# A change to a kernel

A Trainium2 kernel in raw Bass. Each change is traced through the code before it is run; then its result is given, and at the end why.

## The inputs

From the reference program:

~~~python
D_MODEL = 1024
BATCH = 1
SEQ = 256
DEPTH = 1
DEC_BATCH = 1
DEC_SEQ = 64
PAST_LEN = 128
CHUNK = 64
GLA_HEADS = 4
GLA_DK = D_MODEL // 2 // GLA_HEADS
GLA_DV = D_MODEL // GLA_HEADS
GLA_RANK = 16
GLA_GATE_NORM = 16.0
GLA_NORM_EPS = 1e-5
RWKV_HEAD = 64
RWKV_DIM = D_MODEL
RWKV_HEADS = RWKV_DIM // RWKV_HEAD
RWKV_W_RANK = 64
RWKV_A_RANK = 64
RWKV_G_RANK = 128
RWKV_GN_EPS = 64e-5
SSM_INNER = 2 * D_MODEL
SSM_HEADDIM = 64
SSM_HEADS = SSM_INNER // SSM_HEADDIM
SSM_GROUPS = 4
SSM_STATE = 128
SSM_CONV = 4
SSM_CONV_DIM = SSM_INNER + 2 * SSM_GROUPS * SSM_STATE
SSM_NORM_EPS = 1e-5
N_EXPERTS = 64
TOP_K = 8
N_EXPERT_GROUPS = 8
TOPK_GROUPS = 4
D_EXPERT = D_MODEL // 4
D_SHARED = D_EXPERT
ROUTED_SCALE = 2.5
MOE_BLOCK = 256
DN_ALPHA = (2.0 * DEPTH) ** 0.25
DN_BETA = (8.0 * DEPTH) ** -0.25
LN_EPS = 1e-5
N_GATE = 3 * D_MODEL
GLA_PROJ = 2 * GLA_HEADS * GLA_DK + 2 * GLA_HEADS * GLA_DV + GLA_RANK
SSM_PROJ = SSM_INNER + SSM_CONV_DIM + SSM_HEADS
~~~

The reference program's inputs, by name, type and shape:

~~~text
x_prompt: float32 [1, 256, 1024]
x_sample: float32 [1, 64, 1024]
state_gla: float32 [1, 1, 4, 128, 256]
state_rwkv: float32 [1, 1, 16, 64, 64]
state_rwkv_shift: float32 [1, 1, 1, 3328]
state_ssm: float32 [1, 1, 32, 64, 128]
state_ssm_conv: float32 [1, 1, 3, 3072]
ln_in_g: float32 [1024]
ln_in_b: float32 [1024]
w_in: float32 [1, 1024, 14640]
gla_wa2: float32 [1, 16, 512]
gla_ba: float32 [1, 512]
gla_norm_g: float32 [1, 256]
gla_wo: float32 [1, 1024, 1024]
rwkv_mu: float32 [1, 3328]
rwkv_w0: float32 [1, 1024]
rwkv_w2: float32 [1, 64, 1024]
rwkv_a0: float32 [1, 1024]
rwkv_a2: float32 [1, 64, 1024]
rwkv_g2: float32 [1, 128, 1024]
rwkv_k_k: float32 [1, 1024]
rwkv_k_a: float32 [1, 1024]
rwkv_r_k: float32 [1, 16, 64]
rwkv_ln_g: float32 [1, 1024]
rwkv_ln_b: float32 [1, 1024]
rwkv_wo: float32 [1, 1024, 1024]
ssm_conv_w: float32 [1, 4, 3072]
ssm_conv_b: float32 [1, 3072]
ssm_dt_bias: float32 [1, 32]
ssm_a_log: float32 [1, 32]
ssm_d: float32 [1, 32]
ssm_norm_g: float32 [1, 2048]
ssm_wo: float32 [1, 2048, 1024]
w_out: float32 [1, 1024, 1024]
ln1_g: float32 [1, 1024]
ln1_b: float32 [1, 1024]
w_router: float32 [1, 1024, 64]
router_bias: float32 [1, 64]
exp_w1: float32 [1, 64, 1024, 256]
exp_w3: float32 [1, 64, 1024, 256]
exp_w2: float32 [1, 64, 256, 1024]
sh_w1: float32 [1, 1024, 256]
sh_w3: float32 [1, 1024, 256]
sh_w2: float32 [1, 256, 1024]
ln2_g: float32 [1, 1024]
ln2_b: float32 [1, 1024]
~~~

## The kernel

This version passes the check below. Parts that the changes do not touch are left out, as marked.

~~~python
import concourse.bass as bass
from concourse import mybir
from contextlib import ExitStack
FP32 = mybir.dt.float32
I32 = mybir.dt.int32
ALU = mybir.AluOpType
ACT = mybir.ActivationFunctionType
AX = mybir.AxisListType
D = 1024
KT = D // 128
NTOK = 320
TT3 = 3
L = 64
NCH = NTOK // L
NPC = NCH - 1
HIST = 3
CW = HIST + L
T_RW = 0
T_MISC = 26
T_XBC = 27
# ... lines 21 to 23 left out
NT = 115
RING = 4
PRE = 28
HEAD_R, FILL = 4, 8
HEAD_S, FILL_S = 4, 4
HEAD_G, FILL_G = 3, 4
N_RW = PRE + HEAD_R
# ... lines 31 to 35 left out
V_MU, V_W0, V_A0, V_KK, V_KA, V_RK, V_LNG, V_LNB = 0, 26, 34, 42, 50, 58, 66, 74
V_BA, V_GNG, V_CW, V_CB, V_SNG, V_DSK, V_DTB, V_ALOG, V_TOK8 = 82, 86, 88, 184, 208, 224, 240, 241, 242
NV = 245
C_ID, C_ONE, C_BLK, C_M2, C_ML, C_E, C_RST, C_LH, C_PM, C_SEL, C_TRI, C_IOTA = (
    0, 128, 256, 384, 512, 576, 640, 1152, 1280, 1296, 1328, 1456)
NC = 1456 + NTOK
# ... lines 42 to 50 left out
SLOTS = NTOK * TOPK
# ... lines 52 to 54 left out
def hybrid_layer(nc, io):
    ctx = ExitStack()
    with ctx:
        sems = {}
        def sem(name):
            if name not in sems:
                sems[name] = ctx.enter_context(nc.semaphore(name))
            return sems[name]
        ut = nc.dram_tensor("projected", (NT, 128, NCH, CW), FP32, kind="Internal").ap()
        slots = nc.dram_tensor("expert_rows", (SLOTS, D), FP32, kind="Internal").ap()
# ... lines 65 to 67 left out
        CON = sb("constants", NC)
        VEC = sb("feature_vectors", NV)
        HISTS = sb("history", NT, 2, HIST)
        H0 = sb("h0", TT3, D)
        H0T = sb("h0T", KT, NTOK)
        REGION = sb("region", 53100 - (NC + NV + NT * 6 + TT3 * D + KT * NTOK))
        ID, ONE, BLK = (CON[:, c:c + 128] for c in (C_ID, C_ONE, C_BLK))
        M2, ML, E = CON[:, C_M2:C_M2 + 128], CON[:, C_ML:C_ML + 64], CON[:, C_E:C_E + 64]
# ... lines 76 to 82 left out
        def take(*shape):
            n = size(shape)
            v = REGION[:, at[0]:at[0] + n]
            at[0] += n
            return shaped(v, *shape)
# ... lines 88 to 93 left out
        def vec(a, n, w):
            return VEC[:, a:a + n].unsqueeze(2).to_broadcast([128, n, w])
# ... lines 96 to 104 left out
            v = PS[:, b:b + k, :].rearrange("p b n -> p (b n)")
            return shaped(v, *shape)
        WR = take(RING, KT, 128)
# ... lines 108 to 114 stand in the diff
        BIN, KIN, BTOK, KTOK, TT = (take(8, L) for _ in range(5))
        VS, XS, SAS, SS = (take(8, L) for _ in range(4))
# ... lines 117 to 123 stand in the diff
        LORA, G2 = (OT[:, 16:].rearrange("p a b -> p (a b)")[:, k * D:k * D + D] for k in range(2))
        at[0] = mixer_base
        XC, UM, UZ = take(24, L), take(L), take(16, L)
        XS_, XD = take(16, L), take(16, L)
        XDT, XET = take(16, L), take(16, L)
        BT2, CT, BTM, CBM = take(4, 2, L), take(4, L), take(4, 128), take(4, L)
        T1, AB, LB, DT, AC, SELL = take(L), take(L), take(L), take(L), take(L), take(32)
        DAL, NA = take(80), take(1)
        DTS, ACS, ALS, EL = DAL[:, 0:16], DAL[:, 16:32], DAL[:, 32:48], DAL[:, 48:80]
        RD, SEG, EBC, YO, YC, SN = take(16, L), take(16, L), take(16, L), take(16, L), take(16, L), take(2048)
        RG = take(4, L)
        assert at[0] <= REGION.shape[1], at[0]
        at[0] = mixer_base
        UG, UA, WA2 = take(24, L), take(L), take(512)
        T4, AB4, LB4, CS4, EG, EI, EE, QD, KI, KE, SCT, RG4 = (take(4, L) for _ in range(12))
        VT, KET, SG, O8, SQO, RR = take(8, 128), take(4, 128), take(4, 256), take(8, L), take(8, L), take(8, L)
        mixer_end = at[0]
        at[0] = mixer_base
        GT = take(24, NCH, L)
        GTF = GT.rearrange("p t c w -> p t (c w)")
        slot = [[REGION[:, (2 * r + i) * 6144:(2 * r + i) * 6144 + 6144] for i in range(2)] for r in range(3)]
        W13 = [[v[:, 0:4096] for v in pair] for pair in slot]
        W2 = [[v[:, 4096:6144] for v in pair] for pair in slot]
        ROWS = [shaped(REGION[:, (24576 if k < 3 else 0) + k % 3 * 4096:][:, 0:4096], 4, D) for k in range(6)]
        assert mixer_base + 24 * NTOK <= mixer_end
        at[0] = mixer_end
        MG, MTMP, WOUT = take(8, NTOK), take(2, NTOK), take(KT, D)
        assert at[0] <= 36864
        at[0] = 36864
        OH, XE, Y, ACC = take(2, 3, 128), take(KT, 128), take(2, D), take(3, D)
        PLACE, INFO, SIL, GA = take(3, NE), take(3, 2 * NE), take(256), take(2)
        TKI, BN2, MV2, RS2, NM2 = take(2), take(3, 2, 6), take(3, 2), take(3), take(3)
        CNT, FLAGW = take(1), take(1)
        BN1, MV1, RS1 = BN2, MV2, RS2
        assert at[0] <= REGION.shape[1], at[0]
        LN1 = Y
        at[0] = 36864
        WRT, RB, SCO, CHO, TIE3 = take(KT, NE), take(NE), take(3, NE), take(3, NE), take(3, NE)
        SBI, TIE, TIE2, TRK, GTE, CTOT = (take(NE) for _ in range(6))
        TOP, GSC, GM = take(NG, 8), take(8), take(8)
# ... lines 164 to 187 left out
            e.wait_ge(sem("flag"), 1)
            return e.value_load(FLAG[0:1, 0:1], min_val=0, max_val=1)
        LNB = shaped(REGION[:, mixer_base:mixer_base + 2 * D], 2, D)
# ... lines 191 to 197 stand in the diff
            e.drain().then_inc(sem("phase_over"), 1)
            e.wait_ge(sem("phase_over"), ENG * k)
        @block.sync
        def _(sp):
            x = io['x'].rearrange("t p d -> p t d")
            sp.dma_start(H0[:, 0, :], x[:, 0, :]).then_inc(sem("x_first"), 16)
            for k in range(2):
                sp.dma_start(LNB[:, k, :], io['lnv'][k:k + 1, :].to_broadcast([128, D])).then_inc(sem("ln_in"), 16)
            sp.dma_start(H0[:, 1:, :], x[:, 1:, :]).then_inc(sem("x_rest"), 16)
            sp.dma_start(CON[:, :], io['consts']).then_inc(sem("consts_in"), 16)
            def weights(m, i, first=False):
# ... lines 209 to 211 left out
                sp.dma_start(WR[:, i, :, :], io['w_in'][n, :, :, :]).then_inc(sem(f"weights_in{i}"), 16)
            for i in range(RING):
                weights(0, i, first=True)
            sp.dma_start(VEC[:, :], io['vecs']).then_inc(sem("vectors_in"), 16)
            sp.dma_start(HISTS[:, :, :, :], io['hist']).then_inc(sem("vectors_in"), 16)
            for k in range(2):
                sp.dma_start(LORA[64 * k:64 * k + 64], io['small_w'][64 * k:64 * k + 64, k * D:k * D + D]
                             ).then_inc(sem("small_w_in"), 16)
            sp.dma_start(G2, io['small_w'][:, 2 * D:3 * D]).then_inc(sem("small_w_in"), 16)
            with sp.Fori(1, PRE // RING) as m:
                for i in range(RING):
                    weights(m, i)
            for n in range(PRE, N_RW):
                weights(n // RING, n % RING)
# ... lines 226 to 233 stand in the diff
            def state_out(s):
# ... lines 235 to 253 stand in the diff
            state_out(0)
            sp.dma_start(SS, io['st_rwkv']).then_inc(sem("state_in"), 16)
            fill_weights(NPC, range(RING, FILL))
            def conv_rows(c):
                if c > 0:
                    sp.wait_ge(sem("ss_bcs"), c + 1)
                sp.dma_start(XC, ut[T_XBC:T_XBC + 24, :, c, HIST:CW].rearrange("t p w -> p t w")).then_inc(sem("conv_in"), 16)
            def dt_rows(c):
                sp.wait_ge(sem("rows_free"), c + 1)
# ... lines 263 to 277 stand in the diff
            for n in range(N_S0 + HEAD_S // 2, N_SSM):
                weights(n // RING, n % RING)
            for i in range(RING):
                sp.wait_ge(sem(f"store_done{i}"), 16 * (N_S0 // RING + 1))
            def z_rows(c):
                sp.wait_ge(sem("ss_z_free"), c + 1)
                sp.dma_start(UZ, ut[T_Z:T_Z + 16, :, c, HIST:CW].rearrange("t p w -> p t w")).then_inc(sem("ss_z_in"), 16)
# ... lines 285 to 287 left out
            def ssm_out(s):
                sp.wait_ge(sem("ss_state"), (NPC if s == 0 else NCH) + 1)
                sp.dma_start(io['out_ssm'][s], SN).then_inc(sem("state_out"), 16)
                sp.wait_ge(sem("state_out"), 32 + 16 * (s + 1))
            for c in range(NCH):
                z_rows(c)
                ssm_weights(c)
                if c < NPC:
                    conv_rows(c + 1)
                    dt_rows(c + 1)
            ssm_out(0)
            sp.dma_start(SN, io['st_ssm']).then_inc(sem("state_in"), 16)
# ... lines 300 to 303 left out
            sp.dma_start(WA2, io['small_w'][:, 3 * D:3 * D + 512]).then_inc(sem("small_w_in"), 16)
            for i in range(RING):
                sp.wait_ge(sem(f"store_done{i}"), 16 * ((N_G0 + RING - 1 - i) // RING + 1))
            def gla(c):
                sp.wait_ge(sem("rows_free"), c + (NCH + 2))
                sp.dma_start(UA, ut[T_MISC, :, c, HIST:CW]).then_inc(sem("rows_in"), 16)
                sp.wait_ge(sem("gate_silu"), c + NCH)
                sp.dma_start(UG, ut[T_GLA:T_GLA + 24, :, c, HIST:CW].rearrange("t p w -> p t w")).then_inc(sem("rows_in"), 16)
                for f in range(FILL_G if c is not NPC else 0):
                    weights(c * (FILL_G // RING) + (N_GLA + f) // RING, (N_GLA + f) % RING)
            def gla_out(s):
                sp.wait_ge(sem("gl_state"), (NPC if s == 0 else NCH) + 1)
                sp.dma_start(io['out_gla'][s], SG).then_inc(sem("state_out"), 16)
# ... lines 317 to 320 left out
            def mixer_weights(d, q, done):
                sp.wait_ge(sem("tile_done"), done)
                sp.dma_start(WR[:, q, :, :], io['wo'][d, q, :, :, :]).then_inc(sem(f"weights_in{q}"), 16)
            mixer_weights(0, 0, NT)
            gla_out(0)
            sp.dma_start(SG, io['st_gla']).then_inc(sem("state_in"), 16)
# ... lines 327 to 330 left out
            sp.dma_start(WOUT, io['w_out']).then_inc(sem("w_out_in"), 16)
            for k in range(2):
                sp.dma_start(LN1[:, k, :], io['lnv'][2 + k:3 + k, :].to_broadcast([128, D])).then_inc(sem("ln_in"), 16)
            gla_out(1)
            sp.wait_ge(sem("phase_over"), ENG * 4)
            for i in range(RING):
                sp.wait_ge(sem(f"store_done{i}"), 16 * ((NT + RING - 1 - i) // RING + 1))
            def gates(d, p):
                for g in range(3):
                    sp.dma_start(GT[:, 8 * g + d, :, :], ut[T_GATE + 8 * g + d, :, :, HIST:CW]).then_inc(sem(f"gates_in{p}"), 16)
# ... lines 341 to 359 left out
            sp.dma_start(WRT, io['w_router']).then_inc(sem("router_in"), 16)
            sp.dma_start(RB, io['router_bias'].to_broadcast([128, NE])).then_inc(sem("router_in"), 16)
            sp.wait_ge(sem("merged"), 8)
            sp.dma_start(slot[1][1], io['moe_w'][NE, :, :]).then_inc(sem("shared_in"), 16)
            def up_weights(e, r, i):
                sp.dma_start(W13[r][i], io['moe_w'][e, :, 0:4096]).then_inc(sem(f"weights_in{r}"), 16)
            def down_weights(e, r, i):
                sp.dma_start(W2[r][i], io['moe_w'][e, :, 4096:6144]).then_inc(sem(DOWN_IN[r]), 16)
# ... lines 368 to 374 left out
            for k in range(2):
                sp.dma_start(LN2[:, k, :], io['lnv'][4 + k:5 + k, :].to_broadcast([128, D])).then_inc(sem("ln_in"), 16)
# ... lines 377 to 384 left out
            def rows_in(k):
                t, w = k // 2, 128 if k < 4 else 64
                rows = slots[t * 1024:t * 1024 + w * 8, :].rearrange("(p k) d -> p k d", k=8)
                sp.dma_start(ROWS[k][0:w], rows[:, k % 2 * 4:k % 2 * 4 + 4, :]).then_inc(sem(f"rows_in{k}"), 16)
# ... lines 389 to 394 left out
            rows = slots[2048:SLOTS, :].rearrange("(p k) d -> p k d", k=8)
            for h in range(2):
                sp.dma_start(head(ROWS[4], h), rows[:, 4 * h:4 * h + 4, :]).then_inc(sem("halves_in"), 16)
# ... lines 398 to 411 left out
            for t in range(TT3):
# ... lines 413 to 417 left out
                sp.dma_start(io['out_y'][t, 0:w], ACC[0:w, t, :]).then_inc(sem("y_out"), 16)
            sp.wait_ge(sem("y_out"), 16 * TT3)
        @block.tensor
        def _(pe):
            mm, turned = nc.tensor.matmul, nc.tensor.transpose
            def project(m, i):
                n = m * RING + i
                pe.wait_ge(sem(f"weights_in{i}"), (m + 1) * 16)
                pe.wait_ge(sem("tile_moved"), n + 1)
# ... lines 427 to 429 left out
            pe.wait_ge(sem("consts_in"), 16)
# ... lines 431 to 437 left out
            with pe.Fori(0, PRE // RING) as m:
# ... lines 439 to 442 left out
            full = dict(start=True, stop=True)
            def heads(out, lhs, rhs, **kw):
                for j in range(8):
                    for h in range(2):
                        last = mm(head(out(j), h), head(lhs(j), h), head(rhs(j), h), **kw)
                return last
# ... lines 449 to 455 left out
            def front_lora(c):
                pe.wait_ge(sem("rw_low"), c + 1)
                for j in range(8):
                    for q in range(2):
                        for h in range(2):
                            o = j * 128 + 64 * (h ^ q)
                            last = mm(head(b[2 + h][:, j], h ^ q), LORA[64 * h:64 * h + 64, o:o + 64], head(LOW, h), **full)
                last.then_inc(sem("rw_pre"), 1)
                pe.wait_ge(sem("rw_sq"), c + 1)
                mm(bank(5), BLK, SQ.rearrange("p a b -> p (a b)"), **full).then_inc(sem("rw_pre"), 1)
            def front_bonus(c):
# ... lines 467 to 474 stand in the diff
                one = c + 1
                fill(0)
                if c == 0:
                    fill(1)
                    pe.wait_ge(sem("rw_ssc"), 1)
                    values(0)
                    front_bonus(0)
                pe.wait_ge(sem("rw_ops"), one)
                w = banks(0, 2, 8, 2, L)
                for u, lhs in ((w, BIN), (banks(2, 2, 8, 2, L), KIN)):
                    heads(lambda j: u[:, j], lambda j: lhs[:, j], lambda j: AR[:, j], **full).then_inc(sem("rw_scores"), 1)
# ... lines 486 to 488 left out
                heads(lambda j: b[4][:, j], lambda j: SB[:, j, 0], lambda j: E, **full).then_inc(sem("rw_scores"), 1)
                pe.wait_ge(sem("rw_masked"), c * 2 + 2)
                heads(lambda j: b[2][:, j], lambda j: BIN[:, j], lambda j: E, **full)
                heads(lambda j: b[3][:, j], lambda j: KIN[:, j], lambda j: E, **full).then_inc(sem("rw_bktok"), 1)
                for r in range(6):
# ... lines 494 to 496 left out
                    elif r < 5:
                        pe.wait_ge(sem("rw_lva"), c * 4 + r)
                    if r < 5:
                        heads(lambda j: b[4][:, j], lambda j: PTT[:, j, 0], lambda j: PSK[:, r % 2, j],
                              **full).then_inc(sem("rw_power"), 1)
                    pe.wait_ge(sem("rw_lv"), c * 6 + (r + 1))
                    cols = slice(0, 1) if r == 0 else slice(0, 2) if r < 4 else slice(1, 2)
                    heads(lambda j: w[:, j, cols], lambda j: PSK[:, r % 2, j], lambda j: PTT[:, j, cols],
                          **full).then_inc(sem("rw_inverse"), 1)
# ... lines 506 to 509 left out
                    if r == 0:
                        pe.wait_ge(sem("rw_tok"), one)
                        if ahead:
                            front_lora(c + 1)
                    if r == 3:
                        if ahead:
                            pe.wait_ge(sem("rw_ssc"), c + 2)
                        for j in range(8):
                            for q in range(2):
                                o = j * 128 + 64 * q
                                last = mm(head(b[5][:, j], q), G2[:, o:o + 64], GSL, **full)
# ... lines 521 to 526 left out
                heads_onto(lambda j: b[5][:, j], lambda j: AR[:, j, 0], lambda j: SS[:, j], False, True
                           ).then_inc(sem("rw_solved"), 1)
                pe.wait_ge(sem("rw_tt"), one)
                heads_onto(lambda j: b[0][:, j], lambda j: SS[:, j], lambda j: AR[:, j, 1], True, False)
                heads_onto(lambda j: b[0][:, j], lambda j: VS[:, j], lambda j: SK[:, j, 1], False, False)
                pe.wait_ge(sem("rw_copied"), c * 4 + 1)
                heads(lambda j: b[4][:, j], lambda j: TT[:, j], lambda j: XS[:, j], **full).then_inc(sem("rw_solved"), 1)
# ... lines 534 to 540 left out
                if ahead:
# ... lines 542 to 544 left out
                mm(bank(3), BLK, YS.rearrange("p a b -> p (a b)"), **full).then_inc(sem("rw_solved"), 1)
                if ahead:
                    values(c + 1)
                pe.wait_ge(sem("rw_copied"), c * 4 + 4)
# ... lines 549 to 555 stand in the diff
            for n in range(N_S0, N_S0 + HEAD_S // 2):
                project(n // RING, n % RING)
            meet(pe, 2)
            def ssm(c):
# ... lines 560 to 564 left out
                for h in range(2):
                    for k, lhs, rhs in ((0, DT, SEL), (1, AC, SEL), (2, ONE[:, 0:64], SELL)):
                        mm(head(PS, h)[:, 2, 16 * k:16 * k + 16], lhs, rhs[:, h:32:2], **full)
                mm(PS[:, 2, 48:80], ONE, SELL, **full)
                for k in range(2):
                    last = mm(bank(3 + k, 8, L), LH, RD[:, 8 * k:8 * k + 8, :], **full)
# ... lines 571 to 574 left out
                for j in range(16):
                    for h in range(2):
                        last = mm(head(low, h)[:, j], head(XS_, h)[:, j], head(E, h), **full)
                last.then_inc(sem("ss_bc"), 1)
                pe.wait_ge(sem("ss_bcs"), one + 1)
                for g in range(4):
                    for h in range(2):
                        mm(head(bank(5, 4, L, n=256), h)[:, g], BT2[:, g, h], CT[:, g], **full)
# ... lines 583 to 591 left out
                for j in range(16):
                    for h in range(2):
                        mm(head(high, h)[:, j], SN[:, (2 * j + h) * 64:(2 * j + h) * 64 + 64], CT[:, j // 4], **full)
# ... lines 595 to 621 left out
            def gla(c):
# ... lines 623 to 626 left out
                pe.wait_ge(sem("rows_in"), one * 32 + 16 * NCH)
# ... lines 628 to 637 left out
                if c is NPC:
                    pe.wait_ge(sem("tile_moved"), NT + 2)
# ... lines 640 to 661 left out
                pe.wait_ge(sem("squares"), NCH + one)
# ... lines 663 to 837 left out
            for h in range(2):
                last = mm(PS[0:64, back[2][h], :], E, ROWS[4][:, 0, h * 512:h * 512 + 512], start=False, stop=True)
            last.then_inc(sem("tokens"), 1)
            more = overflowed(pe)
            with pe.If(more > 0):
                pe.wait_ge(sem("added"), TT3)
                with pe.Fori(0, NP) as m:
# ... lines 845 to 852 left out
        def _(act):
            def a_(out, in_, f, **kw):
                return nc.scalar.activation(out, in_, f, **kw)
            def root(x, asked, n, done):
                act.wait_ge(sem(asked), n)
                a_(x, x, ACT.Sqrt)
                act.drain().then_inc(sem(done), 1)
            for t in range(TT3):
                w = 128 if t < 2 else 64
                root(RS[:, t:t + 1], "ln_var", t + 1, "ln_rstd")
                act.wait_ge(sem("h_turned"), t + 1)
# ... lines 864 to 870 stand in the diff
            def move(m, i):
                n = m * RING + i
                mixed = isinstance(n, int) and T_XBC <= n < T_XBC + 24
                act.wait_ge(sem("tile_done"), n + 1)
                act.wait_ge(sem(f"store_done{i}"), (m + 1) * 16)
                src = bank(6 + i % 2, NCH, L, n=NTOK)
                a_(STG[:, i, 1:NPC, 0:HIST], src[:, 0:NPC - 1, L - HIST:L], ACT.Copy)
                a_(STG[:, i, 0:NCH:NPC, 0:HIST], HISTS[:, n, :, :], ACT.Copy)
# ... lines 879 to 902 stand in the diff
                a_(WS, WS, ACT.Sigmoid)
                a_(AS, AS, ACT.Sigmoid)
                act.drain().then_inc(sem("rw_sig"), 1)
            def front_exp(c):
                act.wait_ge(sem("rw_cs"), c + 1)
                a_(G, CS, ACT.Exp, scale=-DECAY)
                a_(GI, CS, ACT.Exp, scale=DECAY)
                a_(GP, GP, ACT.Exp, scale=-DECAY)
                act.drain().then_inc(sem("rw_exp"), 1)
            def rwkv(c, late, ahead):
                def fill(f):
                    move(c * (FILL // RING) + (N_RW + f) // RING, (N_RW + f) % RING)
                one, w = c + 1, banks(0, 2, 8, 2, L)
                a_(GSL, GS, ACT.Copy)
                act.wait_ge(sem("rw_vtok"), one)
                a_(VS, b[5], ACT.Copy)
                fill(0)
                fill(1)
                act.wait_ge(sem("rw_bktok"), one)
                a_(BTOK, b[2], ACT.Copy)
                a_(KTOK, b[3], ACT.Copy)
                act.drain().then_inc(sem("rw_tok"), 1)
                for r in range(4):
                    act.wait_ge(sem("rw_inverse"), c * 6 + (r + 1))
                    a_(PTT[:, :, 0, :], w[:, :, 0], ACT.Copy)
                    act.drain().then_inc(sem("rw_lva"), 1)
                    if r == 0 and ahead:
                        front_low(c + 1)
                    if r == 2 and ahead:
                        root(RN, "rw_ssc", c + 2, "rw_rn")
                    if r < 3:
                        fill(2 + r)
                    if r == 0 and late:
                        root(TA, "rw_varc", c, "rw_rstd")
                    if r == 1 and ahead:
                        front_decay(c + 1)
                act.wait_ge(sem("rw_late"), one)
                act.wait_ge(sem("rw_gate"), one)
                a_(GATE, b[5], ACT.Copy)
                act.drain().then_inc(sem("rw_gated"), 1)
                if ahead:
                    front_exp(c + 1)
                fill(5)
                fill(6)
                for f in range(7, FILL):
# ... lines 948 to 957 stand in the diff
            rwkv(NPC, True, False)
            root(TA, "rw_varc", NCH, "rw_rstd")
            for n in range(N_S0, N_S0 + HEAD_S // 2):
                move(n // RING, n % RING)
            meet(act, 2)
            a_(NA, VEC[:, V_ALOG:V_ALOG + 1], ACT.Exp)
            act.drain().then_inc(sem("gates_ready"), 1)
            nc.scalar.sem_inc(sem("ss_bcs"), 1)
# ... lines 966 to 971 left out
            def ssm(c):
                def fill(f):
                    move(c * (FILL_S // RING) + (N_SSM + f) // RING, (N_SSM + f) % RING)
# ... lines 975 to 995 left out
                a_(BTM, bank(2, 4, 128), ACT.Copy)
# ... lines 997 to 1001 left out
                root(RG, "variance", one, "rstd")
                fill(3)
            softplus(0)
            for n in range(N_S0 + HEAD_S // 2, N_SSM):
                move(n // RING, n % RING)
            for c in range(NCH):
                ssm(c)
            move(N_G0 // RING, N_G0 % RING)
# ... lines 1010 to 1016 stand in the diff
                        move(c * (FILL_G // RING) + (N_GLA + f) // RING, (N_GLA + f) % RING)
                one = c + 1
                act.wait_ge(sem("rows_in"), one * 32 + 16 * NCH)
                act.wait_ge(sem("gl_out"), one)
                act.wait_ge(sem("softplus_in"), NCH + one)
# ... lines 1022 to 1026 left out
                a_(VT[0:64], banks(1, 2, 8, 128)[0:64], ACT.Copy)
# ... lines 1028 to 1038 left out
                root(RG4, "variance", NCH + one, "rstd")
                fill(3)
            with act.Fori(0, NPC) as c:
# ... lines 1042 to 1044 left out
            with act.Fori(0, 4) as d2:
                for p in range(2):
                    act.wait_ge(sem(f"gates_in{p}"), d2 * 48 + 48)
                    g = GTF.rearrange("p (g d) w -> p g d w", g=3)[:, :, d2 * 2 + p, :]
                    a_(g, g, ACT.Sigmoid)
                    act.drain().then_inc(sem("gates_ready"), 1)
            def h1_root(t):
                root(RS1[:, t:t + 1], "ln_var", TT3 + t + 1, "ln_rstd")
# ... lines 1053 to 1070 left out
            nc.scalar.sem_inc(sem("x_left"), 1)
# ... lines 1072 to 1098 left out
            with act.If(more > 0):
                with act.Fori(0, NP) as m:
# ... lines 1101 to 1104 left out
            for t in range(TT3):
# ... lines 1106 to 1109 left out
                a_(NM2[0:w, t:t + 1], NM2[0:w, t:t + 1], ACT.Copy, scale=RS2[0:w, t:t + 1])
# ... lines 1111 to 1114 left out
        def _(dve):
            def tt(out, a, b, op):
                return dve.tensor_tensor(out, a, b, op)
# ... lines 1118 to 1120 left out
            def stt(out, a, s, b, op0, op1):
                return dve.scalar_tensor_tensor(out=out, in0=a, scalar=s, in1=b, op0=op0, op1=op1)
            mul, add, sub, mx = ALU.mult, ALU.add, ALU.subtract, ALU.max
            def layer_norm(X, t, g, b, n_ln, BN=BN, MV=MV, RS=RS, w=128, eps=1e-5):
# ... lines 1125 to 1135 left out
                ts(X[:, t, :], X[:, t, :], MV[:, t, 0:1], RS[:, t:t + 1], sub, mul)
                dve.drain()
                tt(X[:, t, :], X[:, t, :], g, mul)
# ... lines 1139 to 1161 stand in the diff
                i, k = n % RING, n - T_XBC
                tap = lambda q: VEC[:, V_CW + 24 * q + k:V_CW + 24 * q + k + 1]
                dve.wait_ge(sem("tile_moved"), n + 3)
                if k >= RING:
                    dve.wait_ge(sem(f"conv_stored{i}"), k // RING * 16)
                ts(CV[:, i], STG[:, i, :, HIST:CW], tap(3), VEC[:, V_CB + k:V_CB + k + 1], mul, add)
# ... lines 1168 to 1174 stand in the diff
                tt(WS, b[2], vec(V_W0, 8, L), add)
                tt(AS, b[3], vec(V_A0, 8, L), add)
                dve.drain().then_inc(sem("rw_wa"), 1)
                dve.wait_ge(sem("rw_pre"), 2 * c + 2)
                ts(RN, b[5], 1e-24, None, mx)
                dve.drain()
                dve.reciprocal(RN, RN)
                dve.drain().then_inc(sem("rw_ssc"), 1)
            def front_sums(c):
# ... lines 1184 to 1187 left out
                tt(GP, CS, WS, sub)
                dve.drain().then_inc(sem("rw_cs"), 1)
            def front_keys(c):
                dve.wait_ge(sem("rw_rn"), c + 1)
                tt(KK, KK, RN, mul)
                dve.drain()
# ... lines 1194 to 1208 stand in the diff
            def rwkv(c, late, ahead):
# ... lines 1210 to 1223 stand in the diff
                       bank(k2, 4, 128), over(M2, 4, 0, 128), mul)
                dve.drain().then_inc(sem("rw_masked"), 1)
                dve.wait_ge(sem("rw_scores"), c * 3 + 2)
# ... lines 1227 to 1231 left out
                tt(PTT[:, :, 1, :], SB[:, :, 0, :], over(E, 8, 0, L), add)
                dve.drain().then_inc(sem("rw_lv"), 1)
                dve.wait_ge(sem("rw_scores"), c * 3 + 3)
# ... lines 1235 to 1240 stand in the diff
                    dve.drain().then_inc(sem("rw_psk"), 1)
                    dve.wait_ge(sem("rw_inverse"), c * 6 + (rd + 1))
                    if rd:
# ... lines 1244 to 1247 left out
                    else:
                        nc.vector.sem_inc(sem("rw_lv"), 1)
                    if rd == 0:
                        convolve(N_RW + c * FILL)
                    elif rd > 1:
                        convolve(N_RW + c * FILL + rd - 1)
                    if rd == 0 and late:
                        late_root()
                    if rd == 1 and ahead:
                        front_rates(c + 1)
                    if rd == 2 and ahead:
# ... lines 1259 to 1268 left out
                if ahead:
                    front_keys(c + 1)
                for f in (4, 5):
                    convolve(N_RW + c * FILL + f)
                dve.wait_ge(sem("rw_solved"), c * 6 + 3)
                tt(SS, SS, b[2], add)
                dve.drain()
                tt(SS, SS, GLAST.unsqueeze(2).to_broadcast([128, 8, L]), mul)
# ... lines 1277 to 1279 left out
                if ahead:
# ... lines 1281 to 1283 left out
                stt(YS, b[3], -1.0 / 64, YS, mul, add)
                dve.drain()
                tt(SQ, YS, YS, mul)
                dve.drain().then_inc(sem("rw_copied"), 1)
                convolve(N_RW + c * FILL + 6)
# ... lines 1289 to 1300 stand in the diff
                rwkv(c, True, True)
            dve.wait_ge(sem("state_in"), 16)
            rwkv(NPC, True, False)
# ... lines 1304 to 1312 left out
            nc.vector.sem_inc(sem("ss_z_free"), 1)
            def step_in(c):
                dve.wait_ge(sem("rows_in"), c * 16 + 16)
                ts(T1, UM, VEC[:, V_DTB:V_DTB + 1], None, add)
                dve.drain()
                stt(AB, T1, -1.0, T1, mul, mx)
                dve.drain().then_inc(sem("softplus_in"), 1)
            def step_out(c):
                dve.wait_ge(sem("softplus_out"), c + 1)
                stt(DT, T1, 0.0, LB, mx, add)
# ... lines 1323 to 1330 left out
            def late(c):
# ... lines 1332 to 1335 left out
                tt(OT[:, 16:32, c * L:c * L + L], YC, vec(V_SNG, 16, L), mul)
                dve.drain()
            def ssm(c):
# ... lines 1339 to 1374 left out
                nc.vector.sem_inc(sem("ss_z_free"), 1)
# ... lines 1376 to 1391 left out
            for c in range(NCH):
                ssm(c)
            late(NPC)
            dve.wait_ge(sem("state_out"), 64)
            meet(dve, 3)
            dve.memset(SG, 0.0)
# ... lines 1398 to 1404 stand in the diff
                tt(T4, bank(0, 4, L, n=256), vec(V_BA, 4, L), add)
                dve.drain()
                stt(AB4, T4, -1.0, T4, mul, mx)
                dve.drain().then_inc(sem("softplus_in"), 1)
                dve.wait_ge(sem("softplus_out"), NCH + one)
                stt(T4, T4, 0.0, LB4, ALU.min, sub)
# ... lines 1411 to 1414 left out
                tt(EE, CS4[:, :, L - 1:L].to_broadcast([128, 4, L]), CS4, sub)
                dve.drain().then_inc(sem("gl_cs"), 1)
                dve.wait_ge(sem("decays"), NCH + one)
                stt(QD, UG[:, 0:4], GLA_SCALE, EG, mul, mul)
# ... lines 1419 to 1425 left out
                nc.vector.sem_inc(sem("rows_free"), 1)
                dve.wait_ge(sem("mixed"), NCH + one)
# ... lines 1428 to 1435 left out
                dve.wait_ge(sem("state_sums"), NCH + one)
                tt(SG, SG, banks(1, 2, 4, 256), add)
                dve.drain().then_inc(sem("gl_state"), 1)
                dve.wait_ge(sem("square_sums"), NCH + one)
# ... lines 1440 to 1443 left out
                dve.wait_ge(sem("rstd"), NCH + one)
# ... lines 1445 to 1480 left out
            def h1(t):
# ... lines 1482 to 1489 left out
                nc.vector.sem_inc(sem("h_ready"), 1)
# ... lines 1491 to 1554 left out
            nc.vector.sem_inc(sem("shared_free"), 2)
# ... lines 1556 to 1571 left out
            for t in range(TT3):
# ... lines 1573 to 1576 left out
                nc.vector.sem_inc(sem("shared_free"), 1)
            nc.vector.sem_inc(sem("y_left"), 1)
            nc.vector.sem_inc(sem("y_right"), 1)
            nc.vector.sem_inc(sem("rows_out"), 2)
# ... lines 1581 to 1646 left out
            with dve.If(more > 0):
                dve.memset(ROWS[0][:, 0, :], 0.0)
                dve.drain().then_inc(sem("cleared"), 1)
                with dve.Fori(0, NP) as m:
# ... lines 1651 to 1681 left out
                    normed(t - 1, 128)
            normed(2, 64)
        @block.gpsimd
# ... lines 1685 to 1705 stand in the diff
            def late_out(c):
                pool.wait_ge(sem("rw_rstd"), c + 1)
                ptt(YS, YS, TA, mul)
                pool.drain()
                ptt(YS, YS, vec(V_LNG, 8, L), mul)
                pool.drain()
                ptt(YS, YS, vec(V_LNB, 8, L), add)
                pool.drain()
                ptt(YS, YS, BVL, add)
                pool.drain()
# ... lines 1716 to 1726 stand in the diff
                    late_out(c - 1)
                pool.tensor_copy(BVL, BV)
                pool.drain().then_inc(sem("rw_late"), 1)
                for f in range(7):
# ... lines 1731 to 1748 stand in the diff
            for c in range(NCH):
                pool.wait_ge(sem("ss_xs"), c + 1)
                if c > 0:
                    pool.wait_ge(sem("ss_yz"), c)
                pool.tensor_tensor(XD, XS_, vec(V_DSK, 16, L), ALU.mult)
# ... lines 1754 to 1757 left out
            pool.drain().then_inc(sem("zeroed"), 1)
            meet(pool, 4)
            last_slot = pool.to_reg(SLOTS - 1)
            def scatter(m, p, n):
                pool.wait_ge(sem("y_left"), n + 2)
                pool.wait_ge(sem("y_right"), n + 2)
                nc.gpsimd.sem_inc(sem("rows_taken"), 1)
# ... lines 1765 to 1768 left out
                nc.gpsimd.sem_inc(sem("rows_out"), 1)
# ... lines 1770 to 1778 left out
            with pool.If(more > 0):
                pool.wait_ge(sem("tokens"), TT3)
                nc.gpsimd.sem_inc(sem("rows_out"), 2)
                pool.wait_ge(sem("slots_zero"), 16 * (SLOTS // 128) * 2)
                with pool.Fori(0, NP // 2 * (NBLK - 1)) as m:
# ... lines 1784 to 1891 left out
def kernel(**inputs):
# ... lines 1893 to 1898 left out
    io = {k: nc.dram_tensor(k, v.shape, _mybir.dt.from_np(v.dtype), kind="ExternalInput").ap() for k, v in a.items()}
    for n, s in _OUTS:
        io['out_' + n] = nc.dram_tensor('out_' + n, s, _mybir.dt.float32, kind="ExternalOutput").ap()
# ... lines 1902 to 1914 left out
~~~

## The check

Each version is built for the chip and then run in the instruction-level simulator with its race detector on. The run must end, and the outputs must be finite and agree with the reference within bounds. A version can fail by a data race, a semaphore race, a deadlock, NaN or inf, wrong values, a read of memory that it has not written, or a refusal by the build. The simulator fills memory that was never written with NaN and refuses most reads of bytes that still belong to an earlier tile.

## Change 1, to the kernel above

~~~diff
--- before.py
+++ after.py
@@ -108,7 +108,7 @@
         STG = take(RING, NCH, CW)
         OT = take(32, NTOK)
         mixer_base = at[0]
-        UR, US = take(26, L + 1), take(26, L)
+        USS = take(2, 26, L)
         LOW, GS = take(L), take(L)
         (WS, AS, CS, GP, G, GI, KK, SQ, K2, KA, TA, BQ, BV, YS) = (take(8, L) for _ in range(14))
         AR = take(8, 2, L)
@@ -117,7 +117,7 @@
         PSK = take(2, 8, L)
         SB, SK = take(8, 2, L), take(8, 2, L)
         PTT = take(8, 2, L)
-        SHO, GLAST, GSL = take(26), take(8), take(L)
+        SHO, GLAST, GSL = take(2, 26), take(8), take(L)
         GATE, BVL, RN, ZERO = take(8, L), take(8, L), take(8, L), take(D)
         CV, CVO = take(RING, NCH, L), take(2, 24, HIST)
         assert at[0] <= REGION.shape[1], at[0]
@@ -191,7 +191,6 @@
         BN = shaped(REGION[:, mixer_base + 2 * D:mixer_base + 2 * D + 36], 3, 2, 6)
         MV = shaped(REGION[:, mixer_base + 2 * D + 36:mixer_base + 2 * D + 42], 3, 2)
         RS = REGION[:, mixer_base + 2 * D + 42:mixer_base + 2 * D + 45]
-        MIX = REGION[:, mixer_base:]
         block = ctx.enter_context(nc.Block())
         ENG = 4
         def meet(e, k):
@@ -226,8 +225,10 @@
             for i in range(RING):
                 sp.wait_ge(sem(f"store_done{i}"), 16 * ((T_MISC - 1 - i) // RING + 2))
             def chunk_rows(c):
-                sp.wait_ge(sem("rw_ur_free"), c + 1)
-                sp.dma_start(UR, ut[0:26, :, c, 2:CW].rearrange("t p w -> p t w")).then_inc(sem("rw_ur_in"), 16)
+                if c > 1:
+                    sp.wait_ge(sem("rw_ops"), c - 1)
+                    sp.wait_ge(sem("rw_vtok"), c - 1)
+                sp.dma_start(USS[:, c % 2], ut[0:26, :, c, HIST:CW].rearrange("t p w -> p t w")).then_inc(sem(f"rw_us{c % 2}"), 16)
             def fill_weights(c, fs):
                 for f in fs:
                     weights(c * (FILL // RING) + (N_RW + f) // RING, (N_RW + f) % RING)
@@ -235,19 +236,18 @@
                 sp.wait_ge(sem("rw_state"), NPC + 1 + s)
                 sp.dma_start(io['out_rwkv'][s], SS).then_inc(sem("state_out"), 16)
                 sp.wait_ge(sem("state_out"), 16 * (s + 1))
-            def shift_out(s):
-                sp.wait_ge(sem("last_rows"), 1 + s)
-                sp.dma_start(io['out_shift'][s], SHO).then_inc(sem("last_rows_out"), 16)
             def clear_rows(c):
                 for a in range(7 * c, min(7 * c + 7, SLOTS // 128)):
                     sp.dma_start(slots[a * 128:a * 128 + 128, :], ZERO).then_inc(sem("slots_zero"), 16)
             chunk_rows(0)
+            sp.wait_ge(sem("zeroed"), 1)
+            for s in range(2):
+                sp.dma_start(io['out_shift'][s], SHO[:, s]).then_inc(sem("last_rows_out"), 16)
             for c in range(NPC - 1):
                 chunk_rows(c + 1)
                 fill_weights(c, range(FILL))
                 clear_rows(c)
             sp.wait_ge(sem("slots_zero"), 16 * (SLOTS // 128))
-            shift_out(0)
             chunk_rows(NPC)
             fill_weights(NPC - 1, range(FILL))
             fill_weights(NPC, range(RING))
@@ -263,15 +263,13 @@
                 sp.dma_start(UM, ut[T_MISC, :, c, HIST:CW]).then_inc(sem("rows_in"), 16)
             for i in range(RING):
                 sp.wait_ge(sem(f"conv_stored{i}"), 16 * (24 // RING))
-            sp.wait_ge(sem("rw_ur_free"), NCH + 1)
-            conv_rows(0)
             sp.wait_ge(sem("rw_ops"), NCH)
             sp.wait_ge(sem("rw_vtok"), NCH)
+            conv_rows(0)
             dt_rows(0)
             for n in range(N_S0, N_S0 + HEAD_S // 2):
                 weights(n // RING, n % RING)
             state_out(1)
-            shift_out(1)
             for s in range(2):
                 sp.dma_start(io['out_conv'][s], CVO[:, s]).then_inc(sem("last_rows_out"), 16)
             sp.wait_ge(sem("last_rows_out"), 64)
@@ -467,8 +465,8 @@
                 pe.wait_ge(sem("rw_bq"), c + 1)
                 mm(bank(3), BLK, BQ.rearrange("p a b -> p (a b)"), **full).then_inc(sem("rw_bonus"), 1)
             def values(c):
-                pe.wait_ge(sem("rw_us"), c + 1)
-                heads(lambda j: b[5][:, j], lambda j: US[:, 16 + j], lambda j: E, **full).then_inc(sem("rw_vtok"), 1)
+                pe.wait_ge(sem(f"rw_us{c % 2}"), c // 2 * 16 + 16)
+                heads(lambda j: b[5][:, j], lambda j: USS[:, c % 2, 16 + j], lambda j: E, **full).then_inc(sem("rw_vtok"), 1)
             def rwkv(c, ahead):
                 def fill(f):
                     project(c * (FILL // RING) + (N_RW + f) // RING, (N_RW + f) % RING)
@@ -549,7 +547,8 @@
                 mm(bank(4), BLK, SQ.rearrange("p a b -> p (a b)"), **full).then_inc(sem("rw_solved"), 1)
             for n in range(PRE, N_RW):
                 project(n // RING, n % RING)
-            front_lora(0)
+                if n == PRE + 1:
+                    front_lora(0)
             for c in range(NPC):
                 rwkv(c, True)
             rwkv(NPC, False)
@@ -864,7 +863,6 @@
                 src = banks(2 * t, 2, KT, 128)
                 a_(H0T[:, :, t * 128:t * 128 + w], src[:, :, 0:w], ACT.Copy).then_inc(sem("h0T_ready"), 1)
             act.wait_ge(sem("vectors_in"), 32)
-            act.wait_ge(sem("stage_zero"), 1)
             for i in range(RING):
                 nc.scalar.sem_inc(sem(f"store_done{i}"), 16)
             nc.scalar.sem_inc(sem("tile_moved"), 2)
@@ -879,24 +877,27 @@
                 a_(STG[:, i, :, HIST:CW], src, ACT.Copy)
                 if mixed:
                     a_(CVO[:, :, n - T_XBC, :], src[:, NPC - 1:NCH, L - HIST:L], ACT.Copy)
+                elif isinstance(n, int) and n < T_MISC:
+                    a_(SHO[:, :, n], src[:, NPC - 1:NCH, L - 1], ACT.Copy)
                 act.drain().then_inc(sem("tile_moved"), 1)
                 if mixed:
                     return
+                if isinstance(n, int) and n < T_MISC:
+                    act.wait_ge(sem("tile_mixed"), n + 1)
+                    act.dma_start(ut[n, :, :, HIST:CW], CV[:, i]).then_inc(sem(f"store_done{i}"), 16)
+                    return
                 act.wait_ge(sem("tile_moved"), n + 3)
                 act.dma_start(ut[n, :, :, :], STG[:, i, :, :]).then_inc(sem(f"store_done{i}"), 16)
-            with act.Fori(0, PRE // RING - 1) as m:
-                for i in range(RING):
-                    move(m, i)
-            act.wait_ge(sem("rw_ur_free"), 1)
-            for n in range(PRE - RING, PRE):
+            for n in range(PRE):
                 move(n // RING, n % RING)
             meet(act, 1)
             b = [bank(k, 8, L) for k in range(6)]
             def front_low(c):
-                act.wait_ge(sem("rw_us"), c + 1)
-                a_(LOW[0:64, :], US[0:64, 24, :], ACT.Tanh)
-                a_(LOW[64:128, :], US[64:128, 24, :], ACT.Copy)
-                a_(GS, US[:, 25, :], ACT.Sigmoid)
+                act.wait_ge(sem(f"rw_us{c % 2}"), c // 2 * 16 + 16)
+                us = USS[:, c % 2]
+                a_(LOW[0:64, :], us[0:64, 24, :], ACT.Tanh)
+                a_(LOW[64:128, :], us[64:128, 24, :], ACT.Copy)
+                a_(GS, us[:, 25, :], ACT.Sigmoid)
                 act.drain().then_inc(sem("rw_low"), 1)
             def front_decay(c):
                 act.wait_ge(sem("rw_wa"), c + 1)
@@ -948,10 +949,13 @@
                     fill(f)
             for n in range(PRE, N_RW):
                 move(n // RING, n % RING)
-            front_low(0)
-            front_decay(0)
-            root(RN, "rw_ssc", 1, "rw_rn")
-            front_exp(0)
+                if n == PRE:
+                    front_low(0)
+                if n == PRE + 1:
+                    front_decay(0)
+                if n == PRE + 2:
+                    root(RN, "rw_ssc", 1, "rw_rn")
+                    front_exp(0)
             rwkv(0, False, True)
             for c in range(1, NPC):
                 rwkv(c, True, True)
@@ -1010,7 +1014,7 @@
             meet(act, 3)
             for n in range(N_G0 + 1, N_GLA):
                 move(n // RING, n % RING)
-            act.wait_ge(sem("zeroed"), 1)
+            act.wait_ge(sem("zeroed"), 2)
             def gla(c):
                 def fill(f):
                     if c is not NPC:
@@ -1139,23 +1143,30 @@
                 dve.drain()
                 tt(X[:, t, :], X[:, t, :], b, add)
                 return dve.drain()
-            dve.memset(STG, 0.0)
-            dve.drain().then_inc(sem("stage_zero"), 1)
+            dve.memset(SS, 0.0)
+            dve.memset(ZERO, 0.0)
+            dve.drain().then_inc(sem("zeroed"), 1)
             dve.wait_ge(sem("ln_in"), 32)
             for t in range(TT3):
                 if t < 2:
                     dve.wait_ge(sem("x_rest" if t else "x_first"), 16)
                 layer_norm(H0, t, LNB[:, 0, :], LNB[:, 1, :], t + 1).then_inc(sem("h_ready"), 1)
-            dve.memset(MIX, 0.0)
-            dve.wait_ge(sem("consts_in"), 16)
             dve.wait_ge(sem("vectors_in"), 32)
-            dve.drain().then_inc(sem("rw_ur_free"), 1)
+            def shift(n):
+                i = n % RING
+                now, out = STG[:, i, :, HIST:CW], CV[:, i]
+                dve.wait_ge(sem("tile_moved"), n + 3)
+                tt(out, STG[:, i, :, HIST - 1:CW - 1], now, sub)
+                dve.drain()
+                stt(out, out, VEC[:, V_MU + n:V_MU + n + 1], now, mul, add)
+                dve.drain().then_inc(sem("tile_mixed"), 1)
+            for n in range(T_MISC):
+                shift(n)
             meet(dve, 1)
             nc.vector.sem_inc(sem("rw_state"), 1)
             dve.wait_ge(sem("consts_in"), 16)
-            dve.wait_ge(sem("vectors_in"), 32)
             b = [bank(k, 8, L) for k in range(6)]
-            r, k, v = US[:, 0:8, :], US[:, 8:16, :], US[:, 16:24, :]
+            rows = lambda c, k: USS[:, c % 2, 8 * k:8 * k + 8]
             def convolve(n):
                 if not T_XBC <= n < T_XBC + 24:
                     return
@@ -1168,7 +1179,7 @@
                 for q in range(3):
                     dve.drain()
                     stt(CV[:, i], STG[:, i, :, q:q + L], tap(q), CV[:, i], mul, add)
-                dve.drain().then_inc(sem("conv_done"), 1)
+                dve.drain().then_inc(sem("tile_mixed"), 1)
                 nc.vector.sem_inc(sem(f"store_done{i}"), 16)
             def front_rates(c):
                 dve.wait_ge(sem("rw_pre"), 2 * c + 1)
@@ -1194,15 +1205,15 @@
                 tt(KA, KK, AS, mul)
                 stt(RN, AS, -1.0, vec(V_KA, 8, L), add, mul)
                 dve.drain()
-                stt(K2, RN, 1.0, k, add, mul)
-                dve.drain()
-                tt(BQ, r, K2, mul)
+                stt(K2, RN, 1.0, rows(c, 1), add, mul)
+                dve.drain()
+                tt(BQ, rows(c, 0), K2, mul)
                 dve.drain()
                 tt(BQ, BQ, vec(V_RK, 8, L), mul)
                 dve.drain().then_inc(sem("rw_bq"), 1)
             def front_bonus(c):
                 dve.wait_ge(sem("rw_bonus"), c + 1)
-                tt(BV, b[3], v, mul)
+                tt(BV, b[3], rows(c, 2), mul)
             def late_root():
                 dve.reciprocal(TA, TA)
                 dve.drain().then_inc(sem("rw_varc"), 1)
@@ -1210,14 +1221,12 @@
                 one = c + 1
                 dve.wait_ge(sem("rw_exp"), one)
                 stt(AR[:, :, 0, :], KK, -1.0, GP, mul, mul)
-                tt(AR[:, :, 1, :], r, G, mul)
+                tt(AR[:, :, 1, :], rows(c, 0), G, mul)
                 dve.drain()
                 tt(BIN, KA, GI, mul)
                 tt(KIN, K2, GI, mul)
                 dve.drain().then_inc(sem("rw_ops"), 1)
                 dve.tensor_copy(GLAST, G[:, :, L - 1])
-                if c > 0:
-                    convolve(N_RW + c * FILL - 1)
                 dve.wait_ge(sem("rw_scores"), c * 3 + 1)
                 for k2 in range(2):
                     tt(SB[:, 4 * k2:4 * k2 + 4].rearrange("p a b c -> p a (b c)"),
@@ -1235,6 +1244,8 @@
                 w = banks(0, 2, 8, 2, L)
                 dve.tensor_copy(PSK[:, 0], b[4])
                 dve.drain().then_inc(sem("rw_psk"), 1)
+                if c > 0:
+                    convolve(N_RW + c * FILL - 1)
                 for rd in range(5):
                     dve.wait_ge(sem("rw_power"), c * 5 + (rd + 1))
                     dve.tensor_copy(PSK[:, (rd + 1) % 2], b[4])
@@ -1289,12 +1300,13 @@
                 dve.wait_ge(sem("rw_solved"), c * 6 + 6)
                 ts(TA, b[4], 1.0 / 64, 64e-5, mul, add)
                 dve.drain()
-            for n in range(PRE - 1, N_RW - 1):
+            for n in range(PRE - 1, PRE + 2):
                 convolve(n)
             front_rates(0)
             front_sums(0)
             front_keys(0)
-            convolve(N_RW - 1)
+            for n in range(PRE + 2, N_RW):
+                convolve(n)
             front_bonus(0)
             rwkv(0, False, True)
             for c in range(1, NPC):
@@ -1398,7 +1410,7 @@
             dve.drain().then_inc(sem("gl_state"), 1)
             nc.vector.sem_inc(sem("rows_free"), 1)
             nc.vector.sem_inc(sem("gl_out"), 1)
-            dve.wait_ge(sem("zeroed"), 1)
+            dve.wait_ge(sem("zeroed"), 2)
             def gla(c):
                 one = c + 1
                 dve.wait_ge(sem("gl_pre"), c * 2 + 1)
@@ -1685,21 +1697,10 @@
         def _(pool):
             meet(pool, 1)
             nc.gpsimd.sem_inc(sem("rows_free"), 1)
-            r, k, v = US[:, 0:8, :], US[:, 8:16, :], US[:, 16:24, :]
             ptt, mul, add, sub = pool.tensor_tensor, ALU.mult, ALU.add, ALU.subtract
-            def front_shift(c, sample=False):
-                pool.wait_ge(sem("rw_ur_in"), c * 16 + 16)
-                ptt(US, UR[:, :, 0:L], UR[:, :, 1:L + 1], sub)
-                pool.drain()
-                ptt(US, US, vec(V_MU, 26, L), mul)
-                pool.drain()
-                ptt(US, US, UR[:, :, 1:L + 1], add)
-                if sample:
-                    pool.wait_ge(sem("last_rows_out"), 16)
-                pool.tensor_copy(SHO, UR[:, :, L])
-                pool.drain().then_inc(sem("rw_us"), 1)
-                nc.gpsimd.sem_inc(sem("rw_ur_free"), 1)
-                ptt(KK, k, vec(V_KK, 8, L), mul)
+            def front_squares(c):
+                pool.wait_ge(sem(f"rw_us{c % 2}"), c // 2 * 16 + 16)
+                ptt(KK, USS[:, c % 2, 8:16], vec(V_KK, 8, L), mul)
                 pool.drain()
                 ptt(SQ, KK, KK, mul)
                 pool.drain().then_inc(sem("rw_sq"), 1)
@@ -1716,11 +1717,10 @@
                 pool.wait_ge(sem("rw_gated"), c + 1)
                 ptt(OT[:, 0:8, bass.ds(c * L, L)], YS, GATE, mul)
                 pool.drain()
-            def rwkv(c, late, ahead, sample=False):
+            def rwkv(c, late, ahead):
                 pool.wait_ge(sem("rw_ops"), c + 1)
-                pool.wait_ge(sem("rw_vtok"), c + 1)
                 if ahead:
-                    front_shift(c + 1, sample)
+                    front_squares(c + 1)
                 if c > 0:
                     store(N_RW + c * FILL - 1)
                 if late:
@@ -1731,18 +1731,15 @@
                     store(N_RW + c * FILL + f)
             def store(n):
                 if T_XBC <= n < T_XBC + 24:
-                    pool.wait_ge(sem("conv_done"), n - T_XBC + 1)
+                    pool.wait_ge(sem("tile_mixed"), n)
                     pool.dma_start(ut[n, :, :, HIST:CW], CV[:, n % RING]).then_inc(sem(f"conv_stored{n % RING}"), 16)
             store(PRE - 1)
-            front_shift(0)
+            front_squares(0)
             for n in range(PRE, N_RW):
                 store(n)
             rwkv(0, False, True)
-            for c in range(1, NPC - 1):
+            for c in range(1, NPC):
                 rwkv(c, True, True)
-            nc.gpsimd.sem_inc(sem("last_rows"), 1)
-            rwkv(NPC - 1, True, True, True)
-            nc.gpsimd.sem_inc(sem("last_rows"), 1)
             rwkv(NPC, True, False)
             late_out(NPC)
             meet(pool, 2)
~~~

### Trace

1. The hunks in order.
- Layout: `USS = take(2, 26, L)` replaces UR and US, and SHO becomes `take(2, 26)`.
- MIX is dropped.
- SP: `chunk_rows` loads alternating USS halves on `rw_us0` and `rw_us1`. `shift_out` becomes two DMAs after `zeroed` >= 1. `conv_rows(0)` moves behind the `rw_ops` and `rw_vtok` waits.
- PE: `values` reads USS, and `front_lora(0)` runs after tile 29.
- ACT: the `stage_zero` wait goes. `move` copies SHO, waits on `tile_mixed` and stores CV for n < 26. The loop is unrolled and the front stages are interleaved. The later `zeroed` wait becomes 2.
- DVE: the STG and MIX memsets go, SS and ZERO are cleared, and `shift(n)` is new. `conv_done` becomes `tile_mixed`, reads use `rows(c, k)`, and one convolve moves.
- Pool: `front_shift` becomes `front_squares`, and `store` waits `tile_mixed` >= n.

2. Space. The old pair took 26*65 + 26*64 = 3354 words and the new one takes 3328, while SHO grows from 26 to 52. The net change is 0. With mixer_base = 4096 + 1340 + 10240 = 15676, the layout ends at 40136 of 44757 words. It fits.

3. STG without its memset. `STG[:, i, 1:NPC, 0:HIST]` fills chunks 1 to 3, `0:NCH:NPC` fills chunks 0 and 4, and `HIST:CW` fills the rest. Every word of a slot is written before `shift(n)` reads `HIST - 1:CW - 1`, which starts at column 2.

4. Arithmetic of `shift`. Formerly it was (prev - now)*mu + now, with prev starting at `2:CW`. Now `tt` gives prev - now and `stt` multiplies by `VEC[:, V_MU + n]` and adds now, with drains between dependent instructions. The values match. The scalar is [128,1] in SBUF and all tensors start at partition 0, so the operands are legal.

5. Can CV be overwritten while its DMA is in flight?
- `shift(4)` waits `tile_moved` >= 7, which is the initial 2 plus moves 0 to 4. `move(4)` first waits `store_done0` >= 32: the initial 16 plus the store of tile 0.
- For n = 25, `move` waits 112 on slot 1: initial plus tiles 1 to 21.
- The first convolutions have no `conv_stored` wait. Tile 27 follows `store_done3` >= 112 (tile 23 stored), tile 28 follows 128 on slot 0 (tile 24), tile 29 the same on slot 1 (tile 25), and tile 30 follows 128 on slot 2 (tiles 22 and 26).
- Each reuse is ordered by a completed DMA.

6. Counts on `tile_mixed`. Shifts give 1 to 26, tile 26 gives none, and convolve 27 gives 27. `pool.wait_ge(sem("tile_mixed"), n)` therefore names exactly tile n, up to 50. ACT's n+1 for n < 26 agrees. All increments come from DVE in order.

7. Could ACT and DVE block each other in the first loop? `move(0)` raises `tile_moved` to 3 before waiting `tile_mixed` >= 1, and `shift(0)` needs 3. Earlier DVE work needs only SP's input loads (`x_first`, `x_rest`, `ln_in`, `vectors_in`) and the roots, which ACT issues before its moves. Both engines proceed through n = 25. Tiles 26 and 27 need no mixing before meet 1.

8. `ut` is read by `chunk_rows(0)` from `HIST` on, the part that CV stores. SP waits slots 0 and 1 at 128 (7 stores each plus initial) and slots 2 and 3 at 112 (6 stores). All 26 tiles have landed. The unwritten history columns of those tiles are not named by any printed read.

9. USS overlays LNB and BN/MV/RS, 2093 words from mixer_base. Their DVE use precedes every `shift`, hence every store that SP waits for, so chunks 0 and 1 may be loaded without another wait. SS and ZERO lie beyond these words, so their early memsets do not hit the LNB DMA.

10. Reuse of a USS half.
- Chunk 2 waits `rw_ops` >= 1 and `rw_vtok` >= 1. DVE's reads of r, k and v for chunk 0 precede `rw_ops`. ACT's reads precede `rw_low`, then `rw_pre`. Pool's KK read precedes `rw_sq`, then `rw_pre`. PE's read is covered by `rw_vtok`.
- Chunk 3 waits 2 and 2, chunk 4 waits 3 and 3.
- Consumers of chunks 0, 2 and 4 wait 16, 32 and 48 on `rw_us0`; chunks 1 and 3 wait 16 and 32 on `rw_us1`. The Trainium skill's DMA page warns against two DMAs in flight on one semaphore. Here the earlier one has been consumed before the next is issued.

11. SSM loads. XC covers words 0 to 1535 and UM 1536 to 1599, both inside USS half 0, last used by chunk 4. `rw_ops` >= 5 and `rw_vtok` >= 5 now precede both. `front_bonus(4)` runs in chunk 3's tail, before that `rw_ops`.

12. SHO. `src[:, NPC - 1:NCH, L - 1]` gives [128,2] for chunks 3 and 4, the two states formerly sent. The copy is drained before `tile_moved`, then comes `tile_mixed`, the store, and SP's `store_done` waits; the output DMAs follow. Two shift and two conv DMAs still total 64 on `last_rows_out`.

13. `zeroed`. SP's wait of 1 is met by DVE early. Pool's increment stands after meet 2 and SSM work that needs SP's later DMAs, so it cannot serve that wait. The two later waits ask for 2.

14. Interleaved start. PE: 28, 29, `front_lora(0)`, 30, 31. ACT: move 28, `front_low`, move 29, `front_decay`, move 30, root, `front_exp`, move 31. DVE convolves 27 to 29 and then runs the front.
- `front_decay` needs `rw_wa`, which needs `rw_pre` 1 and moves only up to 29.
- Project 30 needs `tile_moved` 31, met by move 28. Project 31 needs 32, met by move 29.
- Move 31 needs `store_done3` 128, supplied by convolve 27.
No cycle appears.

15. The moved `convolve(N_RW + c * FILL - 1)`. For c = 1 it is tile 39. Its slot is next wanted by move 43, ACT's fill(3) after inverse round 1, while DVE reaches convolve 39 before the round loop. Its own needs are move 39 and the store of tile 35, both from chunk 0. No cycle.

16. `front_squares(c+1)` lost the `rw_vtok` wait but reads only k rows. KK's old readers precede `rw_ops`. SQ's old PE read is acknowledged by `rw_solved` c*6 + 6, waited by DVE before the next `rw_ops`.

17. What did the MIX memset feed? SS and ZERO are now cleared explicitly, ahead of meet 1 and of SP's wait. The other printed RWKV buffers are written before they are read. Words 40136 to 44757 were zero and now stay unwritten until the expert phase; ACC, INFO, MV2 and RS2 lie there. `h1_root` reads `RS1[:, t:t+1]` on 128 partitions, and the third tile has only 64 tokens. Whether layer_norm's statistics fill all partitions there stands in lines left out. The printed lines show no unwritten read, but this remains open.

18. Weighing. No fault follows from the printed lines. The riskiest new access is DVE writing CV under an ACT-issued store, closed by `act.wait_ge(sem(f"store_done{i}"), (m + 1) * 16)` ahead of `tile_moved`. The residual risk is a hidden reliance on the removed zeros, which would appear as a read of unwritten memory. The forecast is a pass.

Verdict before the run: it passes the check (chance of passing: 77 in 100).

### Result

The version passed the check. It also gave the right result on a Trainium2 chip.

## Why change 1 passed

A near version failed with a semaphore race:

~~~text
SemaphoreRace: Activation (I-8235) waits for semaphore $115 rw_ur_in >= 16, which can be met by SP (I-123) (incremented it to 16) and also by SP (I-127) (incremented it to 32): on hardware the wait may pass after either.
~~~

From that version to this one:

~~~diff
--- before.py
+++ after.py
@@ -229,5 +229,5 @@
                     sp.wait_ge(sem("rw_ops"), c - 1)
                     sp.wait_ge(sem("rw_vtok"), c - 1)
-                sp.dma_start(USS[:, c % 2], ut[0:26, :, c, HIST:CW].rearrange("t p w -> p t w")).then_inc(sem("rw_ur_in"), 16)
+                sp.dma_start(USS[:, c % 2], ut[0:26, :, c, HIST:CW].rearrange("t p w -> p t w")).then_inc(sem(f"rw_us{c % 2}"), 16)
             def fill_weights(c, fs):
                 for f in fs:
@@ -466,5 +466,5 @@
                 mm(bank(3), BLK, BQ.rearrange("p a b -> p (a b)"), **full).then_inc(sem("rw_bonus"), 1)
             def values(c):
-                pe.wait_ge(sem("rw_ur_in"), c * 16 + 16)
+                pe.wait_ge(sem(f"rw_us{c % 2}"), c // 2 * 16 + 16)
                 heads(lambda j: b[5][:, j], lambda j: USS[:, c % 2, 16 + j], lambda j: E, **full).then_inc(sem("rw_vtok"), 1)
             def rwkv(c, ahead):
@@ -894,5 +894,5 @@
             b = [bank(k, 8, L) for k in range(6)]
             def front_low(c):
-                act.wait_ge(sem("rw_ur_in"), c * 16 + 16)
+                act.wait_ge(sem(f"rw_us{c % 2}"), c // 2 * 16 + 16)
                 us = USS[:, c % 2]
                 a_(LOW[0:64, :], us[0:64, 24, :], ACT.Tanh)
@@ -1700,5 +1700,5 @@
             ptt, mul, add, sub = pool.tensor_tensor, ALU.mult, ALU.add, ALU.subtract
             def front_squares(c):
-                pool.wait_ge(sem("rw_ur_in"), c * 16 + 16)
+                pool.wait_ge(sem(f"rw_us{c % 2}"), c // 2 * 16 + 16)
                 ptt(KK, USS[:, c % 2, 8:16], vec(V_KK, 8, L), mul)
                 pool.drain()
~~~

The place most easily broken is the pair of chunk loads. `chunk_rows(0)` and `chunk_rows(1)` go out with no consumer wait between them, because the guard is `if c > 1:`. Both can be in flight.

The near version put every load on `rw_ur_in`. Activation's wait for 16, in `front_low(0)`, could then be met by SP's I-123 or by I-127, which raised it to 32. In that version only `chunk_rows` increments `rw_ur_in`, so the increments to 16 and 32 are the loads of chunks 0 and 1. The DMA skill page gives the rule: two DMAs in flight sharing a semaphore let engine completions of the later one fill the earlier one's count, so use one semaphore per in-flight slot. The near version on the chip: not run.

This version increments `rw_us{c % 2}`, and PE, ACT and Pool wait for `c // 2 * 16 + 16`. Chunks 0, 2, 4 give 16, 32, 48 on one; chunks 1, 3 give 16, 32 on the other.

Within one parity, `sp.wait_ge(sem("rw_ops"), c - 1)` and the `rw_vtok` wait keep chunk c back until chunk c-2 has been consumed. Its consumers had already passed their own waits, so no later increment can meet them. The same two waits protect the reused half of USS.

The trace in hindsight. The forecast was right. Step 10 decided it: "Here the earlier one has been consumed before the next is issued", true per parity semaphore.

Step 17 is false at "now stay unwritten until the expert phase". Y spans words 38656 to 40704 and `LN1 = Y`, so the `lnv` loads issued before `gla_out(1)` write 40136 to 40703 already. RS1, an alias of RS2 in that range, is also used in `h1_root`.

Step 17's open doubt rested on left-out `layer_norm` lines; the pass shows no unwritten read that the check catches. Step 1's "one convolve moves" is short by one: besides the one in `rwkv`, `convolve(30)` now comes after the first front stages, as the `PRE + 2` bounds show. Step 11's place for `front_bonus(4)` and step 16's SQ ordering rested partly on left-out lines too. Step 18 ranked CV reuse as riskiest; the near version broke at the USS loads.

To carry over. When one buffer becomes two alternating halves, check whether two loads can be in flight at once while a wait is for one of them alone, and if so, that each half has its own completion semaphore whose next increment is held back until the previous load has completed or its waiters have passed.
